# A change to a kernel

A Trainium2 kernel in Tile for eight cores. Each change is traced through the code before it is run; then its result is given, and at the end why.

## The inputs

From the reference program:

~~~python
D_MODEL = 1024
BATCH = 1
SEQ = 512
DEPTH = 2
GRID_W = 64
CTX_LEN = 256
EPS = 1e-6
F_FLOOR = 1e-20
N_MOD = 6
HG_WIDTH = 512
HG_HEADS = 4
HG_DIM = HG_WIDTH // HG_HEADS
CHUNK = 16
SC_WIDTH = 512
SC_HALF = SC_WIDTH // 2
CONV_W = 3
IN_COLS = 5 * HG_WIDTH + 3 * SC_WIDTH
SPLITS = tuple(HG_WIDTH * i for i in range(1, 6)) + (5 * HG_WIDTH + SC_WIDTH, 5 * HG_WIDTH + 2 * SC_WIDTH)
PEER_HEADS = 8
PEER_QDIM = 256
PEER_HALF = PEER_QDIM // 2
N_KEYS = 128
N_EXPERTS = N_KEYS * N_KEYS
PEER_TOPK = 16
PEER_BLOCK = 128
kernel_name = 'hybrid_hgrn2_shortconv_peer_dit'
_drawn_inputs = setup_float32
def setup_float32(seed: int = 0) -> dict:
    key = jax.random.key(0)
    ks = jax.random.split(key, 17)
    nrm = lambda k, shape, scale: jax.random.normal(k, shape, jnp.float32) * scale
    mix_w = HG_WIDTH + SC_WIDTH
    return {
        'x': nrm(ks[0], (BATCH, SEQ, D_MODEL), 1.0),
        'c': nrm(ks[1], (BATCH, D_MODEL), 1.0),
        'ctx': nrm(ks[2], (BATCH, CTX_LEN, D_MODEL), 1.0),
        'c_ctx': nrm(ks[3], (D_MODEL,), 1.0),
        'w_mod': nrm(ks[4], (DEPTH, D_MODEL, N_MOD * D_MODEL), 0.5 * D_MODEL ** -0.5),
        'b_mod': nrm(ks[5], (DEPTH, N_MOD * D_MODEL), 0.01),
        'norm1_g': 1.0 + nrm(ks[6], (DEPTH, D_MODEL), 0.1),
        'norm2_g': 1.0 + nrm(ks[7], (DEPTH, D_MODEL), 0.1),
        'w_in': nrm(ks[8], (DEPTH, D_MODEL, IN_COLS), D_MODEL ** -0.5),
        'conv_w': nrm(ks[9], (DEPTH, CONV_W, SC_WIDTH), CONV_W ** -0.5),
        'w_out': nrm(ks[10], (DEPTH, mix_w, D_MODEL), mix_w ** -0.5),
        'lb_logits': nrm(ks[11], (DEPTH, 2, HG_WIDTH), 0.5),
        'peer_wq': nrm(ks[12], (DEPTH, D_MODEL, PEER_HEADS * PEER_QDIM), D_MODEL ** -0.5),
        'peer_subkeys': nrm(ks[13], (DEPTH, PEER_HEADS, 2, N_KEYS, PEER_HALF), PEER_HALF ** -0.5),
        'peer_u': nrm(ks[14], (DEPTH, N_EXPERTS, D_MODEL), D_MODEL ** -0.5),
        'peer_v': nrm(ks[15], (DEPTH, N_EXPERTS, D_MODEL), PEER_HEADS ** -0.5),
        'final_g': 1.0 + nrm(ks[16], (D_MODEL,), 0.1),
    }
def setup_float32(seed=0):
    import zlib
    import numpy as np
    out = dict(_drawn_inputs(seed))
    spreads = {}
    factors = {'ctx': 32.958, 'c_ctx': 21.648}
    for name, (base, spread) in spreads.items():
        noise = np.random.default_rng([zlib.crc32(name.encode()), seed]).standard_normal(out[name].shape)
        drawn = base * np.exp(spread * noise) if base else spread * noise
        out[name] = __import__('jax').numpy.asarray(drawn.astype(out[name].dtype))
    for name, factor in factors.items():
        out[name] = (out[name] * factor).astype(out[name].dtype)
    return out
def setup_inputs():
    return {k: jnp.asarray(v).astype(jnp.bfloat16) for k, v in setup_float32(0).items()}
~~~

## The kernel

This version passes the check below. Parts that the changes do not touch are left out, as marked.

~~~python
import numpy as np
from concourse import mybir
import concourse.bass as bass
BF = mybir.dt.bfloat16
F32 = mybir.dt.float32
I32 = mybir.dt.int32
A = mybir.AluOpType
AF = mybir.ActivationFunctionType
AX = mybir.AxisListType
ET = mybir.EngineType
RG = [list(range(8))]
EPS = 1e-6
# ... lines 13 to 15 left out
CT = 8
# ... lines 17 to 25 left out
def kernel(tc, ins, outs):
    with tc.manual_schedule(engines={ET.PE, ET.DVE, ET.Activation, ET.Pool, ET.SP}):
        body(tc, ins, outs)
def body(tc, ins, outs):
    nc = tc.nc
    V, S, G, T = nc.vector, nc.scalar, nc.gpsimd, nc.tensor
    dma = nc.sync.dma_start
    pid = nc.sync.partition_id()
    def ag(o, i, pat="R p f -> S p R f"):
        with tc.collective(replica_groups=RG, shared_outs=[o], sems=1) as cc:
            (r,) = cc.sems
            inc = cc.remote_dma_broadcast_einops(o, i, remote_sem=r, repeat=pat)
            cc.wait_inc(r, inc, acquire=[o])
    def a2a(o, i, pat="R p S f -> S p R f"):
        with tc.collective(replica_groups=RG, shared_outs=[o], sems=1) as cc:
            (r,) = cc.sems
            inc = cc.remote_dma_broadcast_einops(o, i, remote_sem=r, rearrange=pat)
            cc.wait_inc(r, inc, acquire=[o])
    def rs(o, i, pat="R p S f -> S p f"):
        with tc.collective(replica_groups=RG, shared_outs=[o], shared_ins=[i], sems=1) as cc:
            (r,) = cc.sems
            inc = cc.remote_dma_broadcast_einops(o, i, remote_sem=r, reduce=pat, op=A.add)
            cc.wait_inc(r, inc, acquire=[o], acquire_for_writing=[i])
    def bc(ap, dim, shape):
        return ap.unsqueeze(dim).broadcast_to(shape)
# ... lines 51 to 54 left out
    for m in (1, 2, 4, 8, 16):
        masks.append((t32 > s32) & (xr >= m) & (xr < 2 * m))
# ... lines 57 to 72 left out
    with tc.sbuf_pool(name="pers", bufs=1) as P, tc.psum_pool(name="psa", bufs=3) as PA, tc.psum_pool(name="psb", bufs=5) as PB:
        def psA(shape, dt=F32):
            return PA.tile(shape, dt, name="pa", tag="pa")
        def psB(shape, dt=F32):
            return PB.tile(shape, dt, name="pb", tag="pb")
# ... lines 78 to 97 left out
        skn = P.tile([128, 16, 128], BF, name="skn")
# ... lines 99 to 110 left out
        WO = P.tile([128, 8, 1024], BF, name="WO")
# ... lines 112 to 115 left out
        ident, J, on1024, on128 = mat[:, 0, :], mat[:, 1, :], mat[:, 2, :], mat[:, 3, :]
# ... lines 117 to 123 left out
        def load_wz(l):
            w, o = win(l)
            dma(out=WZ[:, :, 0:64], in_=w[:, :, bass.ds(o + 512, 64)])
            dma(out=WZ[:, :, 64:128], in_=w[:, :, bass.ds(o + 1024, 64)])
        def load_wq(l):
            w, o = win(l)
            dma(out=WQ[:, :, 0:64], in_=w[:, :, bass.ds(o + 1536, 64)])
            dma(out=WQ[:, :, 64:128], in_=w[:, :, bass.ds(o + 3584, 64)])
        def load_wv(l):
            w, o = win(l)
            dma(out=WV[:], in_=w[:, :, bass.ds((pid // 2) * 128, 128)])
# ... lines 135 to 138 left out
        def load_wb(l, h=None):
            w, o = win(l)
            if h != 1:
                dma(out=WC[:, :, 64:128], in_=w[:, :, bass.ds(o + 2560, 64)])
            if h != 0:
                dma(out=WC[:, :, 0:64], in_=w[:, :, bass.ds(o + 3072, 64)])
        def load_wc(l):
            w, o = win(l)
            dma(out=WG[:], in_=w[:, :, 2048:2560])
        def load_w2(l):
            dma(out=WO[:], in_=ins["w_out"][l].rearrange("(k p) d -> p k d", p=128))
        uns, seen = {}, set()
        def load_un(l, j):
            un = P.tile([128, 1024], BF, name="un", tag="un", bufs=3)
            dma(out=un[:], in_=ins["peer_u"][l, 128 * j:128 * j + 128, :])
            uns[(l, j)] = un
            seen.add((l, j))
        def load_sk(l):
            dma(out=skn[:], in_=ins["peer_subkeys"][l].rearrange("h w k q -> (h w k) q").rearrange("(p n) q -> p n q", n=16))
        def load_q(l, qs):
            wv_ = ins["peer_wq"][l].rearrange("(k p) c -> p k c", p=128)
            for q in qs:
                dma(out=wq[:, :, 512 * q:512 * q + 512], in_=wv_[:, :, 512 * q:512 * q + 512])
        def load_v(l, q):
            pv = ins["peer_v"][l].rearrange("(j p) d -> p j d", p=128)
            dma(out=VV[:, 2 * q:2 * q + 2, :], in_=pv[:, 2 * q:2 * q + 2, :])
        def sumsq(a, b, halves=False, fills=None):
            sq = P.tile([128, 8, 96], BF, name="sq", tag="sq", bufs=1)
            p = psB([128, 96])
            for (k0, k1) in ([(0, 4), (4, 8)] if halves else [(0, 8)]):
                S.activation(sq[:, k0:k1, a:b], xT[:, k0:k1, a:b], AF.Square)
                if fills:
                    fills.pop(0)()
                for k in range(k0, k1):
# ... lines 173 to 177 left out
        def warm(rhs, n):
            p = psB([128, 512])
            for _ in range(n):
                T.matmul(p[:], lhsT=ident, rhs=rhs, start=True, stop=True)
        def table(name):
            S.preload_act_table_set(name)
        def gate(ap):
            i = ngate[0]
            ngate[0] += 1
            dma(out=scr[0:1, i:i + 1].bitcast(ap.dtype) if ap.dtype != BF else scr[0:1, i:i + 1].bitcast(BF)[:, 0:1], in_=ap)
        SEGX, SEGC = (0, 64, 0), (64, 96, 1)
        def squares(a, b):
            sq = P.tile([128, 8, 96], BF, name="sq", tag="sq", bufs=1)
            for k0 in (0, 4):
                S.activation(sq[:, k0:k0 + 4, a:b], xT[:, k0:k0 + 4, a:b], AF.Square)
            return sq
        def meansq(sq, a, b):
            p = psB([128, 96])
# ... lines 196 to 198 left out
        def norm_seg(l, gs, seg, after, post=None, split=False):
            norm_b(norm_a(l, gs, seg), after, post, split)
        def norm_a(l, gs, seg):
            a, b, c = seg
            sq = squares(a, b)
            xa = P.tile([128, 8, 64], F32, name="xa", tag="xa", bufs=1)
            V.tensor_tensor(out=xa[:, :, 0:b - a], in0=xT[:, :, a:b], in1=bc(mod(l, gs, c), 2, [128, 8, b - a]), op=A.mult)
            return l, gs, seg, sq, xa
        def norm_b(args, after, post=None, split=False):
            l, gs, (a, b, c), sq, xa = args
            n = b - a
            p = meansq(sq, a, b)
            rt = P.tile([128, 96], F32, name="rt", tag="rt", bufs=1)
            pow_rstd(rt[:, a:b], p[:, a:b])
# ... lines 213 to 215 left out
            for E_, k0, k1 in ([(V, 0, 4), (G, 6, 8), (V, 4, 6)] if split else [(V, 0, 4), (V, 4, 8)]):
                E_.tensor_tensor(out=xa[:, k0:k1, 0:n], in0=xa[:, k0:k1, 0:n], in1=bc(rt[:, a:b], 1, [128, k1 - k0, n]), op=A.mult)
                E_.tensor_tensor(out=d[:, k0:k1], in0=xa[:, k0:k1, 0:n], in1=bc(mod(l, gs - 1, c)[:, k0:k1], 2, [128, k1 - k0, n]), op=A.add)
            after()
        def norm2(l, gs, fills, fill):
            rt = P.tile([128, 96], F32, name="rt", tag="rt", bufs=1)
            xa = P.tile([128, 8, 64], F32, name="xa", tag="xa", bufs=1)
            xac = P.tile([128, 8, 32], F32, name="xac", tag="xac", bufs=1)
            p = sumsq(0, 96, True, fills)
            V.tensor_tensor(out=xa[:], in0=xT[:, :, 0:64], in1=bc(mod(l, gs, 0), 2, [128, 8, 64]), op=A.mult)
            G.tensor_tensor(out=xac[:], in0=xT[:, :, 64:96], in1=bc(mod(l, gs, 1), 2, [128, 8, 32]), op=A.mult)
            pow_rstd(rt[:], p[:])
            fill()
            G.tensor_tensor(out=xac[:], in0=xac[:], in1=bc(rt[:, 64:96], 1, [128, 8, 32]), op=A.mult)
            V.tensor_tensor(out=xa[:], in0=xa[:], in1=bc(rt[:, 0:64], 1, [128, 8, 64]), op=A.mult)
            V.tensor_tensor(out=hq[:, :, 0:64], in0=xa[:], in1=bc(mod(l, gs - 1, 0), 2, [128, 8, 64]), op=A.add)
            G.tensor_tensor(out=hq[:, :, 64:96], in0=xac[:], in1=bc(mod(l, gs - 1, 1), 2, [128, 8, 32]), op=A.add)
            S.activation(hx[:], hq[:, :, 0:64], AF.Copy)
            S.activation(hc[:], hq[:, :, 64:96], AF.Copy)
# ... lines 235 to 237 left out
        def ag_x(with_c=False):
# ... lines 239 to 241 left out
            with tc.collective(replica_groups=RG, shared_outs=[o for o, _ in parts], sems=len(parts)) as cc:
                sems = cc.sems
                incs = [cc.remote_dma_broadcast_einops(o.rearrange("p r k t -> p r (k t)"), i.rearrange("p k t -> p (k t)"),
                                                       remote_sem=sm, repeat="R p f -> S p R f") for sm, (o, i) in zip(sems, parts)]
                for sm, inc, (o, _) in zip(sems, incs, parts):
                    cc.wait_inc(sm, inc, acquire=[o])
        def HCk(k):
            return HCs[k // 4][:, :, k % 4, :]
        def ag_c(make, mid):
            with tc.collective(replica_groups=RG, shared_outs=[t[:] for t in HCs], sems=2) as cc:
                sems, incs = cc.sems, []
                for i in range(2):
                    make(4 * i, 4 * i + 4)
                    incs.append(cc.remote_dma_broadcast_einops(HCs[i][:].rearrange("p r k t -> p r (k t)"), hc[:, 4 * i:4 * i + 4, :].rearrange("p k t -> p (k t)"),
                                                               remote_sem=sems[i], repeat="R p f -> S p R f"))
                mid()
                for sm, inc, t in zip(sems, incs, HCs):
                    cc.wait_inc(sm, inc, acquire=[t[:]])
        with tc.sbuf_pool(name="pro", bufs=1) as R:
            xin = R.tile([96, 1024], BF, name="xin")
# ... lines 262 to 264 left out
            cnd = R.tile([128, 2, 8], BF, name="cnd")
            rowsA = R.tile([18, 128], BF, name="rowsA")
            rowsB = R.tile([42, 128], BF, name="rowsB")
            V.memset(rowsB[:], 0.0)
            matf = R.tile([128, 2, 128], F32, name="matf")
# ... lines 270 to 274 left out
            dma(out=cnd[:, 0, :], in_=ins["c"].rearrange("o (p k) -> p (o k)", k=8))
            dma(out=cnd[:, 1, :], in_=ins["c_ctx"].rearrange("(p k) -> p k", k=8))
            dma(out=wmA, in_=wms[0][:, :, bass.ds(pid * 256, 256)])
            wmB0 = RV[:, 2048:6144].rearrange("p (k c) -> p k c", k=8)
            wmB1 = WO[:].rearrange("p k d -> p (k d)")[:, 0:6144].rearrange("p (k c) -> p k c", k=8)
            def load_wm1():
                dma(out=wmB1, in_=wms[1][:, :, bass.ds(pid * 768, 768)])
            dma(out=rowsA[0:2], in_=ins["b_mod"][0, bass.ds(pid * 256, 256)].rearrange("(j p) -> j p", p=128))
# ... lines 283 to 285 left out
            dma(out=rowsB[0:4], in_=ins["b_mod"][0, bass.ds(pid * 512 + 2048, 512)].rearrange("(j p) -> j p", p=128))
            dma(out=rowsB[4:10], in_=ins["b_mod"][1, bass.ds(pid * 768, 768)].rearrange("(j p) -> j p", p=128))
            dma(out=hvt[64:128].unsqueeze(1), in_=c_hv[bass.ds(pid, 1)].rearrange("o c t -> c o t"))
            ikf = P.tile([128, 128], F32, name="ikf")
            def bulk1():
                gate(HXs[1][0:1, 0, 0, 0:1])
                load_wb(0, 1)
                dma(out=mask[:], in_=c_mask[:])
                load_wv(0)
                dma(out=wmB0, in_=wms[0][:, :, bass.ds(pid * 512 + 2048, 512)])
                load_wc(0)
                dma(out=ikf[:], in_=c_ik[:])
                dma(out=pi[:], in_=c_pi[:])
                dma(out=pf[:], in_=c_pf[:])
                dma(out=ii[:], in_=c_i[:])
# ... lines 301 to 309 left out
            sg = R.tile([128, 2, 8], F32, name="sg")
# ... lines 311 to 313 left out
            pt = psB([128, 8, 96], BF)
            for k in range(8):
                T.transpose(pt[:, k, :], xin[:, 128 * k:128 * k + 128], ident[0:96, 0:96])
            V.tensor_tensor(out=cs[:].rearrange("p k c -> p c k"), in0=sg[:], in1=cnd[:], op=A.mult)
            V.tensor_copy(xT[:], pt[:])
            prw = psB([128, 18], BF)
            T.transpose(prw[:], rowsA[:], ident[0:18, 0:18])
# ... lines 321 to 325 left out
            msA = R.tile([128, 4], F32, name="msA")
            V.tensor_tensor(out=msA[:].rearrange("p (g c) -> p g c", c=2), in0=pm[:], in1=bc(ng[:, 0:2], 2, [128, 2, 2]), op=A.add)
# ... lines 328 to 330 left out
            rt0 = R.tile([128, 96], F32, name="rt0")
            xa0 = R.tile([128, 8, 96], F32, name="xa0")
            pow_rstd(rt0[:], pss[:])
            table("sigmoid_and_others")
            for (a, b, c) in (SEGX, SEGC):
                V.tensor_tensor(out=xa0[:, :, a:b], in0=xT[:, :, a:b], in1=bc(rt0[:, a:b], 1, [128, 8, b - a]), op=A.mult)
            ag(MA[:].rearrange("p (r j) c -> p r (j c)", r=8), msA[:])
            V.tensor_scalar(out=MA[:, 8:16, :], in0=MA[:, 8:16, :], scalar1=1.0, scalar2=None, op0=A.add)
            V.tensor_tensor(out=MA[:, 8:16, :], in0=MA[:, 8:16, :], in1=bc(ng[:, 2:10], 2, [128, 8, 2]), op=A.mult)
            for (a, b, c), d in ((SEGX, hx), (SEGC, hc)):
                for E_, k0, k1 in ([(V, 0, 8)] if c else [(V, 0, 4), (G, 6, 8), (V, 4, 6)]):
                    E_.tensor_tensor(out=xa0[:, k0:k1, a:b], in0=xa0[:, k0:k1, a:b], in1=bc(mod(0, 1, c)[:, k0:k1], 2, [128, k1 - k0, b - a]), op=A.mult)
                    E_.tensor_tensor(out=d[:, k0:k1], in0=xa0[:, k0:k1, a:b], in1=bc(mod(0, 0, c)[:, k0:k1], 2, [128, k1 - k0, b - a]), op=A.add)
                S.activation(hq[:, :, a:b], d[:], AF.Copy)
            ag_x(True)
            bulk1()
            prw2 = psB([128, 42], BF)
            T.transpose(prw2[:], rowsB[:], ident[0:42, 0:42])
# ... lines 349 to 361 left out
            def taps(l):
                G.tensor_tensor(out=dg[64:128, l], in0=bc(ident[64:128, 64:128], 1, [64, 9, 64]), in1=bc(cw[64:128, l], 2, [64, 9, 64]), op=A.mult)
# ... lines 364 to 371 left out
            def mods_ag():
                msB = P.tile([128, 8], F32, name="msB")
                V.tensor_tensor(out=msB[:].rearrange("p (g c) -> p g c", c=2), in0=mb[0][:], in1=bc(ng[:, 18:22], 2, [128, 4, 2]), op=A.add)
                return msB
            def mods_un(parts):
                for t, i, n in parts:
                    m_ = t[:, 8 * i:8 * i + 8, :]
                    G.tensor_scalar(out=m_, in0=m_, scalar1=1.0, scalar2=None, op0=A.add)
                    G.tensor_tensor(out=m_, in0=m_, in1=bc(ng[:, n:n + 8], 2, [128, 8, 2]), op=A.mult)
# ... lines 381 to 383 left out
            def mods_1():
# ... lines 385 to 389 left out
                V.tensor_tensor(out=msC[:].rearrange("p (g c) -> p g c", c=2), in0=pm[:], in1=bc(ng[:, 22:28], 2, [128, 6, 2]), op=A.add)
                ag(MD1[:].rearrange("p (r j) c -> p r (j c)", r=8), msC[:])
                mods_un([(MD1, 1, 10), (MD1, 4, 36)])
        def sk_t(l, q):
            pk = psB([128, 8, 128], BF)
            for i in range(8):
                T.transpose(pk[:, i, :], skn[:, 8 * q + i, :], ident)
            skp.append((q, pk))
        skp = []
        def sk_ev(E_=None):
            for q, pk in skp:
# ... lines 401 to 403 left out
                S.activation(skT[:].rearrange("q h (a n) -> q n (h a)", n=16)[:, 8 * q:8 * q + 8, :], pk[:], AF.Copy)
            skp.clear()
        def mixer(l, X, ctx_path):
# ... lines 407 to 410 left out
            def projx(W, m, k0=0, k1=8, p=None):
                if p is None:
                    p = psA([128, 8, 64])
                for k in range(k0, k1):
# ... lines 415 to 451 left out
            def gate_mm(h):
                if h == 0:
                    gps.append(psA([128, 4, 96]))
# ... lines 455 to 464 left out
            def zgate_a(p, a, b):
                sl = slice(b - 1, a - 1 if a else None, -1)
# ... lines 467 to 478 left out
            def qev(p, a, b):
                sl = slice(b - 1, a - 1 if a else None, -1)
                if full and a:
                    V.tensor_copy(Q0[0:64, a:b], p[0:64])
                else:
                    S.activation(Q0[0:64, a:b], p[0:64], AF.Copy)
                if full and a:
                    V.tensor_copy(Q0[64:128, sl], p[0:64])
                else:
                    S.activation(Q0[64:128, sl], p[0:64], AF.Copy)
# ... lines 489 to 492 left out
            S.activation(cg[64:128, 0:512], qx[64:128], AF.Copy)
# ... lines 494 to 499 left out
            def vx_ev(p):
                S.activation(vT[:, 256:768], p, AF.Copy)
            def vcp():
                S.activation(vT[:, 0:256], projc(WV, 128), AF.Copy)
# ... lines 504 to 508 left out
            def upd(g, m, q=True, E_=None):
# ... lines 510 to 514 left out
                E_.tensor_tensor(out=kv[:, :, 0, :], in0=kv[:, :, 0, :], in1=bc(tv[:, :, 1], 2, [128, n, m]), op=A.mult)
                if q:
                    qv = QP[:, a:b].rearrange("p (n w m) -> p n w m", w=2, m=m)
                    E_.tensor_tensor(out=qv[:, :, 1, :], in0=qv[:, :, 1, :], in1=bc(tv[:, :, 0], 2, [128, n, m]), op=A.mult)
                E_.tensor_tensor(out=tots[m][:, a // (2 * m):b // (2 * m)], in0=tv[:, :, 0], in1=tv[:, :, 1], op=A.mult)
            def lev_mm(g, m):
# ... lines 521 to 524 left out
                for d in range(2):
                    dk = slice(64 * d, 64 * d + 64)
                    if m <= 16:
                        pd = psB([128, nt, 32])
                        for n, p in enumerate(tl):
# ... lines 530 to 532 left out
                    elif m == 32:
                        pd = psB([128, nt, 32])
                        for n, p in enumerate(tl):
# ... lines 536 to 538 left out
                    else:
                        pd = psB([128, nt, 64])
                        for n, p in enumerate(tl):
                            c0 = 128 * p
                            T.matmul(pd[0:64, n, :], lhsT=KS[dk, c0:c0 + 64], rhs=QP[dk, c0 + 64:c0 + 128], start=True, stop=True)
                    pds.append(pd)
                return pds
            def lev_cp(g, m, pds):
                a, b = g
                nt = b - a
                for d, pd in enumerate(pds):
                    if m <= 16:
                        li = 0 if m == 0 else m.bit_length()
                        V.copy_predicated(out=AD[:, d, a:b, :], mask=bc(mask[:, li, :], 1, [128, nt, 32]), data=pd[:])
# ... lines 553 to 555 left out
                    elif m == 32:
                        for b2 in range(2):
                            S.activation(AT[64 * b2:64 * b2 + 32, d, a:b, 64 * b2 + 32:64 * b2 + 64], pd[64 * b2:64 * b2 + 32], AF.Copy)
                    else:
                        S.activation(AT[0:64, d, a:b, 64:128], pd[0:64], AF.Copy)
                if m == 16:
                    late.append(g)
# ... lines 563 to 568 left out
            def vals_t(g):
                pvt = psB([128, 4, 128], BF)
                for n, p in enumerate(range(*g)):
                    T.transpose(pvt[:, n, :], vT[:, 128 * p:128 * p + 128], ident)
                S.activation(v[:, g[0]:g[1], :], pvt[:, 0:g[1] - g[0], :], AF.Copy)
            def vals_r(g):
                prx = psB([128, 4, 128])
                T.matmul(prx[:, 0:g[1] - g[0]], lhsT=J, rhs=v[:, g[0]:g[1], :], start=True, stop=True)
                S.activation(vr[:, g[0]:g[1], :], prx[:, 0:g[1] - g[0]], AF.Copy)
# ... lines 578 to 590 left out
            def ux():
                V.tensor_tensor(out=u[64:128, 0:512], in0=hvs[0][64:128], in1=cg[64:128, 0:512], op=A.mult)
                S.activation(bg[0:64, 0:512], hvs[0][0:64], AF.Copy)
            def ux_a():
                S.activation(bg[:, 0:512], hvs[0], AF.Copy)
# ... lines 596 to 599 left out
            def uc():
                V.tensor_tensor(out=u[64:128, 512:768], in0=hvs[1][64:128], in1=cg[64:128, 512:768], op=A.mult)
                S.activation(bg[0:64, 512:768], hvs[1][0:64], AF.Copy)
# ... lines 603 to 635 left out
            def step(g, m, nxt):
                pd = lev_mm(g, m)
                pend.append((g, m, pd))
# ... lines 639 to 705 left out
            def ocv_send():
                if full:
                    msB = mods_ag()
                    with tc.collective(replica_groups=RG, shared_outs=[cvr[:], MB[:]], sems=2) as cc:
                        s1, s2 = cc.sems
                        i1 = cc.remote_dma_broadcast_einops(cvr[:], ocv[:], remote_sem=s1, rearrange="R p S f -> S p R f")
                        i2 = cc.remote_dma_broadcast_einops(MB[:], msB[:], remote_sem=s2, repeat="R p f -> S p R f")
                        cc.wait_inc(s1, i1, acquire=[cvr[:]])
                        cc.wait_inc(s2, i2, acquire=[MB[:]])
                else:
                    a2a(cvr[:], ocv[:])
            def kt_ev(ps_, gi):
                ps_ = list(ps_)
                pk = psB([128, 4, 128], BF)
                for n, p in enumerate(ps_):
                    T.transpose(pk[:, n, :], KS[:, 128 * p:128 * p + 128], ident)
                if gi:
                    V.tensor_copy(KT[:, ps_[0]:ps_[-1] + 1, :], pk[:, 0:len(ps_), :])
                else:
                    S.activation(KT[:, ps_[0]:ps_[-1] + 1, :], pk[:, 0:len(ps_), :], AF.Copy)
            natb = [1, 0, 5, 4, 3, 2]
            def loc_mm(ps_):
                pl = psB([128, 4, 128])
                for n, p in enumerate(ps_):
# ... lines 730 to 732 left out
            def states(plc, plx):
                tot = tots[64]
                for p in range(5):
# ... lines 736 to 740 left out
                    S.activation(SF[0:64, p + 1, :], ST[0:64, p, :], AF.Copy)
                    if p < 4:
                        S.activation(SB[64:128, p + 1, :], ST[64:128, p, :], AF.Copy)
# ... lines 744 to 750 left out
            def outs_b(base, cnt, po):
                ops = []
                for i in range(cnt):
                    pfw, pbw = base + i, base + cnt - 1 - i
                    if pfw:
                        ops.append((pfw, i, SF[:, pfw, :], QP[:, 128 * pfw:128 * pfw + 128]))
                    if pbw:
                        lo, hi = 128 * pbw, 128 * pbw + 127
                        ops.append((pbw, i, SB[:, pbw, :], QP[:, hi:lo - 1:-1]))
                ops.sort(key=lambda o: o[0])
                left = [sum(o[1] == i for o in ops) for i in range(cnt)]
                for n, (_, i, st_, q) in enumerate(ops):
                    left[i] -= 1
                    T.matmul(po[:, i, :], lhsT=st_, rhs=q, start=False, stop=n == len(ops) - 1)
            if full:
# ... lines 766 to 769 left out
                S.activation(cg[64:128, 512:768], qc[64:128], AF.Copy)
# ... lines 771 to 778 left out
            else:
# ... lines 780 to 795 left out
                cx, vv = [fn for _, fn in cut_proj(WC, 128, cx_ev)], [fn for _, fn in cut_proj(WV, 128, vx_ev)]
# ... lines 797 to 823 left out
            if full:
                outs_b(0, 2, pc_)
                S.activation(osb[:, :, 64:96], pc_[:].rearrange("p i (h t) -> p (i h) t", h=4), AF.Copy)
            outs_b(2, 4, po)
            S.activation(osb[:, :, 0:64], po[:].rearrange("p i (h t) -> p (i h) t", h=2), AF.Copy)
# ... lines 829 to 831 left out
            S.activation(cv2[0:64], cvv[:, :, 0, :], AF.Copy)
# ... lines 833 to 837 left out
            py = [psA([128, 4, 96]) for _ in range(2)]
            if full:
                taps(1)
                G.tensor_copy(ik[:], bc(ikf[:], 2, [128, 128, CT]))
# ... lines 842 to 850 left out
            for dt in range(8):
                for k in range(4):
                    T.matmul(py[dt // 4][:, dt % 4, 0:nl], lhsT=WO[:, 4 + k, 128 * dt:128 * dt + 128], rhs=cv2[:, k, :], start=k == 0 and dt % 4 == 0, stop=False)
            warm(WO[:, 0, 0:512], 2 if full else 3)
# ... lines 855 to 857 left out
            pn = psB([128, 4, 96])
# ... lines 859 to 864 left out
            if full:
# ... lines 866 to 868 left out
                warm(WO[:, 0, 0:512], 2)
            else:
                u_t(l, 0)
                u_t(l, 1)
                warm(WO[:, 0, 0:512], 1)
# ... lines 874 to 877 left out
            for dt in range(8):
                for k in range(4):
                    T.matmul(py[dt // 4][:, dt % 4, 0:nl], lhsT=WO[:, k, 128 * dt:128 * dt + 128], rhs=orc[:, k, :], start=False, stop=k == 3 and dt % 4 == 3)
            for hf in range(2):
                t = X.tile([128, 4, nl], F32, name="gt", tag="gt", bufs=1)
                for a, b, c in ((SEGX, SEGC) if full else (SEGX,)):
                    V.tensor_tensor(out=t[:, :, a:b], in0=py[hf][:, :, a:b], in1=bc(mod(l, 2, c)[:, 4 * hf:4 * hf + 4], 2, [128, 4, b - a]), op=A.mult)
                V.tensor_tensor(out=xT[:, 4 * hf:4 * hf + 4, 0:nl], in0=xT[:, 4 * hf:4 * hf + 4, 0:nl], in1=t[:], op=A.add)
            if full:
# ... lines 887 to 889 left out
                norm2(l, 4, [lambda: warm(WO[:, 0, 0:512], 2), lambda: (u_t(l, 1, False), warm(WO[:, 0, 0:512], 1))], lambda: (u_ev(), u_t(l, 2), u_t(l, 3, False)))
                warm(WO[:, 0, 0:512], 4)
                u_ev()
            else:
                u_t(l, 2, False)
                warm(WO[:, 0, 0:512], 1)
                norm_seg(l, 4, SEGX, ag_x, lambda: (u_ev(), u_t(l, 3)), True)
                u_t(l, 4)
                warm(WO[:, 0, 0:512], 2)
            u_release(l)
        uTs = {}
        def u_t(l, j, now=True):
            un = uns.pop((l, j))
            pu = psB([128, 8, 128], BF)
            for k in range(8):
                T.transpose(pu[:, k, :], un[:, 128 * k:128 * k + 128], ident)
            uT = P.tile([128, 8, 128], BF, name="uT", tag="uT", bufs=5)
            def ev():
                if j == npre[l] - 1 or j % 3 == 2 and j >= npre[l]:
                    V.tensor_copy(uT[:], pu[:])
                else:
                    S.activation(uT[:], pu[:], AF.Copy)
            uev.append(ev)
# ... lines 913 to 915 left out
            if j < npre[l]:
                held.append(j)
# ... lines 918 to 943 left out
        def peer(l, X, hook, last=None):
# ... lines 945 to 950 left out
            for n, q in enumerate((0, 2, 1, 3)):
# ... lines 952 to 960 left out
                else:
                    S.activation(qt, pq[:, :, 0:NT], AF.Copy)
                qts[q] = qt
            scs = []
            for xi in range(2):
                p = psB([128, 4, 128])
# ... lines 967 to 970 left out
                scs.append(p)
            if full:
                p = psB([128, 4, 128])
# ... lines 974 to 976 left out
                scs.append(p)
# ... lines 978 to 999 left out
            def prep(xi):
                def fn():
                    V.scalar_tensor_tensor(out=E[:, 4 * xi:4 * xi + 4].bitcast(I32), in0=scs[xi][:].bitcast(I32), scalar=-128,
                                           in1=bc(ii[:], 1, [128, 4, 128]), op0=A.bitwise_and, op1=A.bitwise_or)
                return fn
            def top1(i0, i1):
                def fn():
                    for i in range(i0, i1):
                        V.max(VI[:, 0, i, 0:8], E[:, i, :])
                    for i in range(i0, i1):
                        V.match_replace(out=E[:, i, :], in_to_replace=VI[:, 0, i, 0:8], in_values=E[:, i, :], imm_value=-3e38)
                    for i in range(i0, i1):
# ... lines 1012 to 1015 left out
            for i in range(0, nhp, 2):
                st.append((1.25, top1(i, i + 2), None))
            def cands():
# ... lines 1019 to 1026 left out
                for (a0, a1) in ((0, 1), (1, 2), (2, 3), (3, 4), (4, 5), (5, 8), (8, 16)):
                    na, nb = a1 - a0, 16 // (a0 + 1)
                    V.tensor_tensor(out=dst[:, :, off:off + na * nb].rearrange("t h (a b) -> t h a b", b=nb),
                                    in0=bc(src[:, :, 0, a0:a1], 3, [128, n2, na, nb]),
                                    in1=bc(src[:, :, 1, 0:nb], 2, [128, n2, na, nb]), op=A.add)
                    off += na * nb
                V.scalar_tensor_tensor(out=CE[:].bitcast(I32), in0=CAC[:, 0].bitcast(I32), scalar=-64,
                                       in1=bc(pi[:], 1, [128, nh, NC_]), op0=A.bitwise_and, op1=A.bitwise_or)
                G.tensor_tensor(out=CAC[:, 1], in0=CAC[:, 1], in1=bc(pf[:, 0, :], 1, [128, nh, NC_]), op=A.add)
            st.append((3.0, cands, None))
# ... lines 1037 to 1045 left out
            for h in range(0, nh, 3 if nh == 6 else 2):
                st.append((1.2, top16(CE, W8, h, h + (3 if nh == 6 else 2)), None))
            def gate1():
# ... lines 1049 to 1051 left out
                G.tensor_tensor(out=MP[:], in0=MK[:], in1=bc(pf[:, 1, :], 1, [128, nh, NC_]), op=A.mult)
                V.tensor_tensor(out=CAC[:, 1], in0=CAC[:, 1], in1=MK[:], op=A.mult)
            st.append((1.2, gate1, None))
            for h in range(0, nh, 3 if nh == 6 else 2):
                st.append((1.2, top16(CAC[:, 1], PAv, h, h + (3 if nh == 6 else 2)), None))
# ... lines 1057 to 1059 left out
            st.append((0.8, gate2, None))
            for h in range(0, nh, 3 if nh == 6 else 2):
                st.append((1.2, top16(EX, PBv, h, h + (3 if nh == 6 else 2)), None))
            def unpack():
# ... lines 1064 to 1072 left out
                V.tensor_tensor(out=SL[:, 2], in0=GE[:], in1=bc(ZR[:], 2, [128, nh, 16]), op=A.mult)
            def selt():
                pt = psB([128, 3, 96], BF)
                for i in range(3):
                    for g in range(2):
                        q = slice(64 * g, 64 * g + 64)
                        T.transpose(pt[q, i, 0:64], SL[q, i, 0:4, :].rearrange("p h k -> p (h k)"), ident[q, q])
                    if full:
                        for g in range(4):
                            q = slice(32 * g, 32 * g + 32)
                            T.transpose(pt[q, i, 64:96], SL[q, i, 4:6, :].rearrange("p h k -> p (h k)"), ident[q, q], tile_position=(32 * g, 32 * g))
                V.tensor_copy(sel[:], pt[:, :, 0:NT])
            st.append((2.0, unpack, selt))
# ... lines 1086 to 1088 left out
            def batch(c, s):
# ... lines 1090 to 1092 left out
                def now():
                    e2 = X.tile([128, 128, CT], BF, name="e2", tag="e2", bufs=2)
                    e1 = X.tile([128, 128, CT], BF, name="e1", tag="e1", bufs=2)
                    V.tensor_tensor(out=e2[:], in0=ik[:], in1=bc(sel[:, 1, t0:t0 + CT], 1, [128, 128, CT]), op=A.is_equal)
                    V.tensor_tensor(out=e1[:], in0=ik[:], in1=bc(sel[:, 0, t0:t0 + CT], 1, [128, 128, CT]), op=A.is_equal)
                    V.tensor_tensor(out=e1[:], in0=e1[:], in1=bc(sel[:, 2, t0:t0 + CT], 1, [128, 128, CT]), op=A.mult)
                    ee[0] = (e1, e2)
                def later():
# ... lines 1101 to 1104 left out
                    for w in range(CT // 4):
                        pg = psB([128, 4, 128])
# ... lines 1107 to 1109 left out
                        q0 = CT * s + 4 * w
                        o = gs_[:, :, :, q0:q0 + 4].rearrange("p s i t -> p t (s i)")
                        S.activation(o, pg[:], AF.Copy)
# ... lines 1113 to 1121 left out
            for c in range(nch):
                for s in range(nb_[c]):
                    st.append(batch(c, s))
# ... lines 1125 to 1127 left out
            def pump(budget, stop=0):
                for fn in pend:
                    if fn is selt:
                        mid.append(fn)
# ... lines 1132 to 1136 left out
                while len(st) > stop and budget > 0:
# ... lines 1138 to 1140 left out
                    if later is not None:
                        pend.append(later)
# ... lines 1143 to 1193 left out
            def finish(c, V=V, k0=0, k1=8):
                a, b = chunks[c]
                yr = yrs[c][:, k0:k1]
                t = P.tile([128, 8, 32], F32, name="yt", tag="yt", bufs=1)[:, k0:k1, 0:b - a]
                V.tensor_tensor(out=t, in0=yr, in1=bc(mod(l, 5, 1 if a >= 64 else 0)[:, k0:k1], 2, [128, k1 - k0, b - a]), op=A.mult)
                V.tensor_tensor(out=xT[:, k0:k1, a:b], in0=xT[:, k0:k1, a:b], in1=t, op=A.add)
            def send_half(h, ys):
                k = slice(4 * h, 4 * h + 4)
# ... lines 1202 to 1214 left out
            pumps = {(0, 0): 3, (0, 1): 3, (0, 2): 0, (0, 3): 3} if full else {(0, 0): 3}
            pump(3)
            for c, (a, b) in enumerate(chunks):
                n = b - a
                mults(c)
                ys = new_ys(c) if c not in yss else yss[c]
                for d2 in range(4):
                    py = psA([128, 2, 8, n])
                    for dd in range(2):
                        dt = 2 * d2 + dd
                        for j in range(16):
                            T.matmul(py[:, dd], lhsT=VV[:, j, 128 * dt:128 * dt + 128], rhs=act[:, j, :, a:b], start=j == 0, stop=j == 15)
                    if d2 == 1 and (c == 1 or c and full):
                        finish(c - 1)
                        hook(c, 0)
                    S.activation(ys[:, :, 2 * d2:2 * d2 + 2, :].rearrange("p s d t -> p d s t"), py[:], AF.Copy)
                    if d2 == 2 and c < 2:
                        if ("r", c + 1) not in GSs:
                            pump(0)
                        mults(c + 1)
                    pump(pumps.get((c, d2), 0))
                    if full and c == 2 and d2 == 2:
                        send_half(0, ys)
                        finish(2, G, 0, 4)
                        hook(c, 9)
                    if full and c == 2 and d2 == 1:
                        hook(c, 1)
                    elif d2 >= 2 and (c == 1 or c and full):
                        hook(c, d2 - 1)
                if full and c == 2:
                    send_half(1, ys)
                else:
                    send(c, ys)
            return finish
        def load_next():
            load_sk(1)
            for j in range(3):
                load_un(1, j)
        nrm = {}
        def ctx_0(k0, k1):
            if k0 == 0:
                nrm[0] = P.tile([128, 8, 32], F32, name="xac", tag="xac", bufs=1)
            G.tensor_tensor(out=nrm[0][:, k0:k1], in0=xT[:, k0:k1, 64:96], in1=bc(mod(1, 1, 1)[:, k0:k1], 2, [128, k1 - k0, 32]), op=A.mult)
        with tc.sbuf_pool(name="mix0", bufs=1, reuse_waits="tile") as X:
            mixer(0, X, None)
        with tc.sbuf_pool(name="peer0", bufs=1, reuse_waits="tile") as X:
            def hook0(c, i):
                if c == 1 and i == 0:
                    load_next()
                if c == 2 and i == 0:
                    nrm[1] = norm_a(1, 1, SEGX)
                if c == 2 and i == 1 and 1 in nrm:
                    norm_b(nrm.pop(1), ag_x)
                    table("sigmoid_and_others")
                if i == 9:
                    ctx_0(0, 4)
            finish0 = peer(0, X, hook0)
        def ctx_a():
            finish0(2, G, 4, 8)
            sq = P.tile([128, 8, 96], BF, name="sq", tag="sq", bufs=1)
            S.activation(sq[:, :, 64:96], xT[:, :, 64:96], AF.Square)
            ctx_0(4, 8)
            xa = nrm[0]
            nrm[0] = sq, xa
            gate(xa[0:1, 4, 0:1])
            load_q(1, (0,))
        def ctx_b(early, mid):
            sq, xa = nrm[0]
            p = psB([128, 32])
            for k in range(8):
                T.matmul(p[:], lhsT=on1024, rhs=sq[:, k, 64:96], start=k == 0, stop=k == 7)
            rt = P.tile([128, 96], F32, name="rt", tag="rt", bufs=1)
            pow_rstd(rt[:, 64:96], p[:])
            early()
            table("sigmoid_and_others")
            def make(k0, k1):
                G.tensor_tensor(out=xa[:, k0:k1], in0=xa[:, k0:k1], in1=bc(rt[:, 64:96], 1, [128, k1 - k0, 32]), op=A.mult)
                G.tensor_tensor(out=hc[:, k0:k1], in0=xa[:, k0:k1], in1=bc(mod(1, 0, 1)[:, k0:k1], 2, [128, k1 - k0, 32]), op=A.add)
            ag_c(make, mid)
            gate(HCs[1][0:1, 0, 0, 0:1])
# ... lines 1295 to 1345 stand in the diff
            busy = HXs[0][:, 0:2].rearrange("p r k t -> p (r k t)")
            def hook1(c, i):
                if i == 0:
                    fs[0] = final_a(0)
                elif i == 1:
                    fs[0] = final_b(0, F, *fs[0])()
                else:
                    final_d(0, final_c(0, fs[0]))
            finish1 = peer(1, X, hook1, last_send)
            warm(busy, 4)
            finish1(1)
            ob1 = final_b(1, F, *final_a(1))()
            p1 = final_c(1, ob1)
            warm(busy, 1)
# ... lines 1360 to 1367 stand in the diff
                i1 = cc.remote_dma_broadcast_einops(wos[0], ots[0], remote_sem=sems[0], repeat="R p f -> S p R f")
                final_d(2, final_c(2, ob2()))
                i2 = cc.remote_dma_broadcast_einops(wos[1], ots[1], remote_sem=sems[1], repeat="R p f -> S p R f")
                cc.wait_inc(sems[0], i1, acquire=[wos[0]])
                cc.wait_inc(sems[1], i2, acquire=[wos[1]])
            out_dma(1)
            out_dma(2)
        return
~~~

## The check

Each version is built for the chip and then run in the instruction-level simulator with its race detector on. The run must end, and the outputs must be finite and agree with the reference within bounds. A version can fail by a data race, a semaphore race, a deadlock, NaN or inf, wrong values, a read of memory that it has not written, or a refusal by the build. The simulator fills memory that was never written with NaN and refuses most reads of bytes that still belong to an earlier tile. Tile gives a tile its slot at its first write; tiles of one tag take their slots in the order in which the code first writes them, while other ready work may be reordered; a deadlock over slots is found when the kernel is built.

## Change 1, to the kernel above

~~~diff
--- before.py
+++ after.py
@@ -1295,51 +1295,42 @@
             load_q(1, (2, 1))
         with tc.sbuf_pool(name="mix1", bufs=1, reuse_waits="tile") as X:
             mixer(1, X, (ctx_a, ctx_b))
-        FIN = [(0, 32, 0), (32, 56, 32), (56, 64, 64)]
+        FIN = [(0, 32), (32, 56), (56, 64)]
+        OT, WX = [], []
+        for h, (a, b) in enumerate(FIN):
+            OT.append(skn[0:4 * (b - a)].rearrange("p a b -> p (a b)")[:, 256 * h:256 * h + 256])
+            WX.append(WO[0:4 * (b - a)].rearrange("p k d -> p (k d)")[:, 2048 * h:2048 * h + 2048].rearrange("p (r d) -> p r d", r=8))
         def final_a(h):
-            a, b, _ = FIN[h]
+            a, b = FIN[h]
             sq = squares(a, b)
             xa = P.tile([128, 8, 64], F32, name="xa", tag="xa", bufs=1)[:, :, 0:b - a]
             V.tensor_tensor(out=xa, in0=xT[:, :, a:b], in1=bc(ng[:, 44:52], 2, [128, 8, b - a]), op=A.mult)
             return sq, xa
         def final_b(h, X, sq, xa):
-            a, b, _ = FIN[h]
+            a, b = FIN[h]
             p = meansq(sq, a, b)
             rt = X.tile([128, 32], F32, name=f"rtf{h}")
             pow_rstd(rt[:, 0:b - a], p[:, a:b])
             ob = X.tile([128, 8, 32], BF, name=f"ob{h}")
             return lambda: (V.tensor_tensor(out=ob[:, :, 0:b - a], in0=xa, in1=bc(rt[:, 0:b - a], 1, [128, 8, b - a]), op=A.mult), ob)[1]
         def final_c(h, ob):
-            a, b, q0 = FIN[h]
-            q = slice(q0, q0 + b - a)
-            pts = []
-            for k0 in (0, 4):
-                pt = psB([96, 4, 128], BF)
-                for k in range(4):
-                    T.transpose(pt[q, k, :], ob[:, k0 + k, 0:b - a], ident)
-                pts.append(pt)
-            return pts
-        def final_d(h, pts):
-            a, b, q0 = FIN[h]
-            q = slice(q0, q0 + b - a)
-            ot = skn[q].rearrange("p a b -> p (a b)")[:, 0:1024]
-            for i, pt in enumerate(pts):
-                o, p = ot[:, 512 * i:512 * i + 512], pt[q].rearrange("t k d -> t (k d)")
-                if h == 2 and i:
-                    S.activation(o, p, AF.Copy)
-                else:
-                    V.tensor_copy(o, p)
+            n = FIN[h][1] - FIN[h][0]
+            pt = psB([4 * n, 2, 128], BF)
+            for k in range(2):
+                T.transpose(pt[:, k, :], ob[:].rearrange("p (q k) t -> p k t q", k=2)[:, k, 0:n], ident)
+            return pt
+        def final_d(h, pt):
+            V.tensor_copy(OT[h], pt[:].rearrange("p k d -> p (k d)"))
         def out_dma(h):
-            a, b, q0 = FIN[h]
-            dma(out=outs[0][0].rearrange("(r t) d -> t r d", t=64)[a:b], in_=WO[q0:q0 + b - a])
-        ot0 = skn[0:32].rearrange("p a b -> p (a b)")[:, 0:1024]
+            a, b = FIN[h]
+            dma(out=outs[0][0].rearrange("(r t) (q d) -> t q r d", t=64, q=4)[a:b].rearrange("t q r d -> (t q) r d"), in_=WX[h])
         def last_send(o, i):
-            with tc.collective(replica_groups=RG, shared_outs=[WO[0:32], o], shared_ins=[i], sems=2) as cc:
+            with tc.collective(replica_groups=RG, shared_outs=[WX[0], o], shared_ins=[i], sems=2) as cc:
                 s1, s2 = cc.sems
                 i2 = cc.remote_dma_broadcast_einops(o, i, remote_sem=s2, reduce="R p S f -> S p f", op=A.add)
-                i1 = cc.remote_dma_broadcast_einops(WO[0:32], ot0, remote_sem=s1, repeat="R p f -> S p R f")
+                i1 = cc.remote_dma_broadcast_einops(WX[0], OT[0], remote_sem=s1, repeat="R p f -> S p R f")
                 cc.wait_inc(s2, i2, acquire=[o], acquire_for_writing=[i])
-                cc.wait_inc(s1, i1, acquire=[WO[0:32]])
+                cc.wait_inc(s1, i1, acquire=[WX[0]])
             out_dma(0)
         with tc.sbuf_pool(name="fin", bufs=1, reuse_waits="tile") as F, tc.sbuf_pool(name="peer1", bufs=1, reuse_waits="tile") as X:
             fs = {}
@@ -1360,8 +1351,7 @@
             finish1(2)
             ob2 = final_b(2, F, *final_a(2))
             warm(busy, 1)
-            ots = [skn[q].rearrange("p a b -> p (a b)")[:, 0:1024] for q in (slice(32, 56), slice(64, 72))]
-            wos = [WO[32:56], WO[64:72]]
+            ots, wos = OT[1:], WX[1:]
             with tc.collective(replica_groups=RG, shared_outs=wos, sems=2) as cc:
                 sems = cc.sems
                 final_d(1, p1)
~~~

### Trace

1. The hunks in order.
 - `FIN` loses its third field, the partition offset.
 - New `OT[h]`: `skn[0:4n]`, columns 256h to 256h+256. New `WX[h]`: `WO[0:4n]`, columns 2048h to 2048h+2048, seen as [4n, 8, 256].
 - `final_a` and `final_b` only unpack differently.
 - `final_c`: one `psB` tile [4n, 2, 128] BF instead of two of [96, 4, 128]; two transposes instead of eight, with a rearranged `ob` as input.
 - `final_d`: one `V.tensor_copy` to `OT[h]`; the ScalarE branch is gone.
 - `out_dma`: a new DRAM view and source `WX[h]`.
 - `last_send`: `WX[0]`, `OT[0]` replace `WO[0:32]`, `ot0`; semaphores s1, s2 are unchanged.
 - Last collective: `ots, wos = OT[1:], WX[1:]`.

2. Sizes. `FIN` gives n = 32, 24, 8, so 4n = 128, 96, 32 partitions. `skn` is [128, 16, 128], or 2048 columns per partition; `OT` uses 0:256, 256:512, 512:768. `WO` is [128, 8, 1024], or 8192 columns; `WX` uses 0:2048, 2048:4096, 4096:6144. All are in bounds and pairwise disjoint by column. The list slices give h = 1 and h = 2 in the order in which the collective indexes them, `ots[0]` and `ots[1]`.

3. Transpose input. `ob` is [128, 8, 32], so feature block j, token t is at element 32j + t. `"p (q k) t -> p k t q", k=2` makes j = 2q + k, with steps k: 32, t: 1, q: 64. After `[:, k, 0:n]` the shape is [128, n, 4]. At h=0, k=0, output row m = 4t + q: row 0 reads element 0, row 1 element 64, row 3 element 192, row 4 element 1, row 127 (t=31, q=3) element 223. At k=1 row 127 reads 255, the last element of the tile. At h=1 the last row is 95 (t=23, q=3): 192+23 = 215 for k=0. At h=2 row 31 (t=7, q=3) reads 199. Are any of these unwritten? `ob[:, :, 0:b - a]` writes all eight j for t < n, so t = 24..31 at h=1 stay unwritten, but `0:n` stops at 23. Only written bytes are read.

4. Is the input legal for TensorE? `T.transpose(pt[:, k, :], ...)` has data with two free dims, [1, n] and [64, 4], which do not merge. The Trainium skill's SBUF page describes an engine operand as one start address with step/count pairs in a 4-D layout, with partitions from dim 0 alone. Here dim 0 is the 128 rows of `ob` and the later steps stay inside its row of 256 elements. The stationary count is 4n ≤ 128 columns and the contraction is 128, matching `ident` [128, 128]. The output is [4n, 128], BF like the input. The printed kernel elsewhere flattens before transposing (`SL[...].rearrange("p h k -> p (h k)")`), so a two-free-dim input is new. Whether the builder compares shapes strictly in `transpose` is not shown. This stays as residual doubt; the instruction itself can express the pattern.

5. PSUM. Each `pt` partition holds 2×128×2 = 512 bytes, in one bank. A 2-byte transpose writes pairs as words; the output runs are 128 elements, even, starting at bytes 0 and 256, both 4-byte aligned. The second transpose clears the bank's written bits, but not the data, and these 2-byte transposes do not accumulate, so the first half survives. Output starts at partition 0 with 128, 96 or 32 rows, whole quadrants. Formerly the outputs started at 32 and 64; nothing now needs a column tile position.

6. Slots. `psb` has 5 bufs. `p1 = final_c(1, ob1)` is held over `warm(busy, 1)`, `meansq` of h=2 and another `warm`, until `final_d(1, p1)`. That is one held slot where there were two; the others are used and released. Pressure falls, so no new wait on slots appears.

7. Evacuation. `pt[:].rearrange("p k d -> p (k d)")` is [4n, 256] contiguous and `OT[h]` is [4n, 256]. VectorE reads bf16 PSUM and writes SBUF, which is allowed. One PSUM tensor input only. Removing the ScalarE copy removes a second writer, and with it its wait; the send now depends on the one VectorE write of `OT[2]`, which is traced as an access of `skn`.

8. Values. Row 4t+q, column 128k+p holds feature 128(2q+k)+p = 256q + 128k + p of token a+t. So the row is the quarter q of that token's 1024 features. The broadcast `"R p f -> S p R f"` maps [4n, 256] from core R to `WX[h][:, R, :]`, f = 256; shapes agree with [4n, 8, 256].

9. Output. `"(r t) (q d) -> t q r d", t=64, q=4` on [512, 1024] gives r=8, d=256 and steps t 1024, q 256, r 65536, d 1. After `[a:b]`, merging (t q) needs step t = 4·256 = 1024: it holds. For h=1, t=32, q=0, r=7 goes to row 480, column 0; the source is partition 0, `WX[1][0, 7, :]`, core 7's token 32. For h=2, the last partition 31 is t=63, q=3, columns 768:1024. All 64 tokens × 4 quarters × 8 cores are covered once, and DRAM writes of the three DMAs are disjoint. Descriptors: at h=0, 1024 runs of 512 bytes, far below 65,535 per engine.

10. Does `WX[0]` overwrite `WO` that a peer still reads? Its bytes now include partitions 32..127 of columns 0:2048, which are mixer weights. The last readers are the `py` matmuls and `warm(WO[:, 0, 0:512], ...)`, all in `mixer(1, ...)`, issued before `peer(1, ...)`. `shared_outs=[WX[0], o]` names the whole new range, so the readiness of each receiver covers those reads. The old range touched the same weight rows' partitions 0:32 and stood under the same kind of declaration; here the declared range grew along with the written one. Warm-ups in the tail use `busy`, a view of `HXs[0]`, not `WO`.

11. Does `OT[0]` overwrite `skn` still in use? `skn` is read by `sk_t` transposes, whose results feed the scores of `peer(1)`. `final_d(0, ...)` comes from `hook1` at c=1, d2=3, after scores and selection. VectorE's write takes a tracked wait on those reads. The send of `OT[0]` sits in `last_send`; its call inside `peer` is left out, and the hook's `final_d` at c=1 precedes `send(1, ys)` in the printed loop.

12. Overlap of the two collectives. `out_dma(0)` reads columns 0:2048 while remote data may land in columns 2048:6144: disjoint bytes. `out_dma(1)` and `out_dma(2)` follow `cc.wait_inc(sems[0], i1, acquire=[wos[0]])` and the one for `sems[1]`, each with its own semaphore. A remote write of `OT[1]` reads columns 256:512 while `final_d(2)` writes 512:768: no shared byte.

13. Weighing. No race, unwritten read or misplaced value was found. The riskiest new access is the two-free-dim transpose input of step 4; its reads are closed by `ob[:, :, 0:b - a]` in `final_b` and its order by the feature count in step 8, leaving a possible builder refusal on shape. The enlarged remote write is closed by `shared_outs=[WX[0], o]`. The version is expected to pass.

Verdict before the run: it passes the check (chance of passing: 83 in 100).

### Result

The version was refused by the build.

~~~text
AssertionError: matmul: the stationary operand (lhsT) lowers to [[256, 128], [1, 32], [64, 4]], which must be a [K, M] pattern with exactly one free dimension (got 3 dims including the partition dim); slice or rearrange lhsT so its free dims merge (the compiler back end: "RHS AP can only have one free dimension")
~~~

## Trying a fix

The build refuses the data operand of `T.transpose` in `final_c`, which becomes the matmul's stationary operand. Its pattern [[256, 128], [1, 32], [64, 4]] is h = 0: 128 partitions with a row of 256 elements, 32 tokens at step 1, then 4 quarters at step 64. Merging t and q would need a token step of 4 · 64 = 256, but it is 1, so two free dimensions remain where one is allowed. The line set off by the change is the `"p (q k) t -> p k t q"` view; h = 1 and h = 2 have the same slip with counts 24 and 8. A repair must store each k half with t outside q, contiguously. `final_b` is the place, since VectorE already writes `ob` there and can write it strided; another copy is then unnecessary, and the row order 4t + q stays.

~~~diff
--- before.py
+++ after.py
@@ -1312,11 +1312,16 @@
             rt = X.tile([128, 32], F32, name=f"rtf{h}")
             pow_rstd(rt[:, 0:b - a], p[:, a:b])
-            ob = X.tile([128, 8, 32], BF, name=f"ob{h}")
-            return lambda: (V.tensor_tensor(out=ob[:, :, 0:b - a], in0=xa, in1=bc(rt[:, 0:b - a], 1, [128, 8, b - a]), op=A.mult), ob)[1]
+            ob = X.tile([128, 2, 128], BF, name=f"ob{h}")
+            n = b - a
+            def mul():
+                for k in range(2):
+                    V.tensor_tensor(out=ob[:, k, 0:4 * n].rearrange("p (t q) -> p q t", q=4), in0=xa.rearrange("p (q k) t -> p k q t", k=2)[:, k], in1=bc(rt[:, 0:n], 1, [128, 4, n]), op=A.mult)
+                return ob
+            return mul
         def final_c(h, ob):
             n = FIN[h][1] - FIN[h][0]
             pt = psB([4 * n, 2, 128], BF)
             for k in range(2):
-                T.transpose(pt[:, k, :], ob[:].rearrange("p (q k) t -> p k t q", k=2)[:, k, 0:n], ident)
+                T.transpose(pt[:, k, :], ob[:, k, 0:4 * n], ident)
             return pt
         def final_d(h, pt):
~~~

Each transpose now reads `ob[:, k, 0:4 * n]`, one free dimension of 128, 96 or 32 elements, all written by the two multiplies. Column 4t + q of half k holds block 2q + k, so the outputs keep their order. `ob` still takes 512 bytes per partition. The new VectorE patterns have two free dimensions each, which is ordinary. The remaining risk is a fault in the reshaped sends or the output DMA that the refusal hid. Chance of passing: 84 in 100.

The patched version passed the check.

The run confirms that the two contiguous slices lift the refusal and that the check holds; the patched version was not run on a chip. The patch cures the fault. It keeps the quarter-row sends and two transposes per chunk, and gives up the single multiply, now two with a permuted output. A flattening copy of `ob` ahead of the transposes in `final_c` would be another place. The words "must store each k half with t outside q, contiguously" ask for too much: to keep the row order 4t + q, it is enough that the token step is four times the quarter step, as in an `ob` stored token by token with its eight blocks side by side (steps 8 and 2), which merges into one free dimension of step 2.

## Why change 1 failed

The deciding rule comes from the message: the data of a TensorE transpose is lowered as the stationary operand, a [K, M] pattern that may keep only one free dimension. Before the change, `T.transpose(pt[q, k, :], ob[:, k0 + k, 0:b - a], ident)` read one feature block at a time, one run of tokens, which met it.

On a chip. The build refuses this version, so no program exists and nothing reaches a chip.

The trace in hindsight. Step 4 went wrong. It found "[1, n] and [64, 4], which do not merge", then relied on the four-dimension operand layout as permission and left the rest as "residual doubt; the instruction itself can express the pattern". That layout is general to engine operands; that the stationary operand may use all of it was assumed. The printed code pointed the other way: `SL[q, i, 0:4, :].rearrange("p h k -> p (h k)")` is flattened before its transpose, and every other printed transpose input has one free dimension. Step 4 noticed the flattening and gave it little weight.

Step 13 named the access as the riskiest and left a refusal on shape open, yet expected a pass; what it closed, the reads and the order, does not bear on the shape. In step 10 the old `WO[0:32]` covered all 8192 columns, so the new range is larger in partitions and smaller in columns. Both hold 262,144 elements (32 × 8192 and 128 × 2048), so "grew" in step 10 and "enlarged" in step 13 are false as to size.

To carry over. When a change feeds a rearranged view to a transpose or as `lhsT`, write out its lowered steps and counts and check that the free dims merge into one; a general operand layout does not show that the stationary operand may keep two.
